# A change to a kernel

A Trainium2 kernel in raw Bass. Each change is traced through the code before it is run; then its result is given, and at the end why.

## The inputs

From the reference program:

~~~python
D_MODEL = 1024
BATCH = 1
SEQ = 256
DEPTH = 1
MEM_LEN = 256
HEAD_DIM = 64
LRU_WIDTH = D_MODEL // 2
LRU_BLOCKS = 8
LRU_BLOCK_W = LRU_WIDTH // LRU_BLOCKS
CONV_W = 4
LRU_C = 8.0
MOBA_HEADS = 4
MOBA_WIDTH = MOBA_HEADS * HEAD_DIM
MOBA_BLOCK = 256
MOBA_TOPK = 3
Q_CHUNK = 128
MEM_HEADS = 4
MEM_WIDTH = MEM_HEADS * HEAD_DIM
MIX_WIDTH = LRU_WIDTH + MOBA_WIDTH + MEM_WIDTH
IN_WIDTH = 2 * LRU_WIDTH + 3 * MOBA_WIDTH + MEM_WIDTH
D_FF = ((8 * D_MODEL // 3 + 127) // 128) * 128
NORM_EPS = 1e-6
DEPTH_2 = 2
CHUNK = 64
Q_BLOCK = 128
EPS = 1e-6
MAX_OFFSET = 4096
HG_HEADS = 4
HG_DK = 128
HG_DV = 128
HG_WIDTH = HG_HEADS * HG_DV
MLA_HEADS = 8
MLA_NOPE = 64
MLA_ROPE = 32
MLA_V = 64
MLA_Q_LORA = 384
MLA_KV_LORA = 256
MLA_DQK = MLA_NOPE + MLA_ROPE
MLA_WIDTH = MLA_HEADS * MLA_V
ROPE_BASE = 10000.0
N_EXPERTS = 16
N_GROUPS = 4
EXPERTS_PER_GROUP = N_EXPERTS // N_GROUPS
TOPK_GROUPS = 1
TOP_K = 2
D_EXPERT = 512
IN_COLS = int(sum(IN_SIZES))
_drawn_inputs = setup_inputs
def setup_inputs(seed=0):
    out = dict(first_inputs(seed))
    for name, value in second_inputs(seed + 1).items():
        if name != "x":
            out[name + "_2"] = value
    return out
def setup_inputs(seed=0):
    import zlib
    import numpy as np
    out = dict(_drawn_inputs(seed))
    spreads = {}
    factors = {'ffn1_norm': 3.167,
     'mix_norm': 4.784,
     'mem_norm': 8.0,
     'lru_a_b': 27.211,
     'lru_x_b': 21.348,
     'moba_q_norm': 6.528,
     'moba_k_norm': 4.124,
     'mem_q_norm': 5.165,
     'mem_k_norm': 8.0,
     'ffn2_norm': 3.191,
     'norm1_g_2': 4.068,
     'hg_lb_logits_2': 4.631,
     'hg_norm_g_2': 29.069,
     'q_norm_g_2': 21.704,
     'kv_norm_g_2': 19.268,
     'final_g_2': 8.724,
     'lru_conv_b': 3.359,
     'norm2_g_2': 8.0,
     'router_bias_2': 8.0}
    for name, (base, spread) in spreads.items():
        noise = np.random.default_rng([zlib.crc32(name.encode()), seed]).standard_normal(out[name].shape)
        drawn = base * np.exp(spread * noise) if base else spread * noise
        out[name] = __import__('jax').numpy.asarray(drawn.astype(out[name].dtype))
    for name, factor in factors.items():
        out[name] = (out[name] * factor).astype(out[name].dtype)
    return out
~~~

## The kernel

This version passes the check below. Parts that the changes do not touch are left out, as marked.

~~~python
from contextlib import ExitStack
import numpy as np
import concourse.bass as bass
from concourse import mybir
F32 = mybir.dt.float32
F32R = mybir.dt.float32r
I32 = mybir.dt.int32
U8 = mybir.dt.uint8
ALU = mybir.AluOpType
ACT = mybir.ActivationFunctionType
AX = mybir.AxisListType
P = 128
SEQ = 256
T = SEQ // P
D = 1024
KC = D // P
# ... lines 17 to 23 left out
HGH, DK = 4, 128
QL, KVL, ROPE, NOPE, MV = 384, 256, 32, 64, 64
MH = 8
DQK = NOPE + ROPE
NE, NG, EPG, DE = 16, 4, 4, 512
CHUNK = 64
FB = 256
RING = 6
TILE = 2048
# ... lines 33 to 36 left out
ADA = 6 * D
ADA_LOOP, ADA_EDGE = 1280, 512
ADA_OPS = 6 * KC
ARENA = 27200
PICKS = T * SEQ + P
# ... lines 42 to 50 stand in the diff
def ffn_pos(n, kind, c):
    if kind == "down":
        return 3 * n - 1 if c == n - 1 else 3 * c + 4
    off = {"gate": 0, "up": 1}[kind]
    return off if c == 0 else 3 * c - 1 + off
def build(nc, a):
    ctx = ExitStack()
    with ctx:
# ... lines 59 to 62 left out
        bank = [ctx.enter_context(nc.psum_tensor(f"bank{i}", [P, 512], F32)) for i in range(8)]
# ... lines 64 to 68 left out
        ring = sb("ring", [P, RING, TILE])
# ... lines 70 to 92 left out
        ranks = sb("ranks", [P, 3, NE])
# ... lines 94 to 96 left out
        fits = sb("fits", [P, 8], I32)
        by_slot = sb("by_slot", [P, 8])
        w_slot = by_slot[:, 0:1]
# ... lines 100 to 104 left out
        def view(at, *shape):
            n = int(np.prod(shape))
            assert at + n <= ARENA, (at, shape)
            v = arena[:, at:at + n]
            if len(shape) == 2:
                v = v.rearrange("p (a b) -> p a b", b=shape[1])
            if len(shape) == 3:
                v = v.rearrange("p (a b c) -> p a b c", b=shape[1], c=shape[2])
            if len(shape) == 4:
                v = v.rearrange("p (a b c d) -> p a b c d", b=shape[1], c=shape[2], d=shape[3])
            return v
# ... lines 116 to 185 left out
        tail_hi = rounded("tail_hi", 4096, 2, TILE)
# ... lines 187 to 191 left out
        h_full = tuple(z[:, :, :].rearrange("p a b -> p (a b)").rearrange("p (k s) -> p k s", k=4) for z in (small_a, small_b))
# ... lines 193 to 195 left out
        cb = view(0, NE, SEQ)
        sel = view(4096, NE, P)
        ep = view(6144, HGH * SEQ)
        combT = view(7168, SEQ)[0:NE, :]
        xg = view(0, KC, PICKS)
        xw_quarter = view(5120, KC, QUART)
        xw_half = view(5632, KC, HALF)
        xw_wide = view(6144, KC, P)
        key = view(7424, NE)
        own_key = view(7440, 1)
        own_off = view(7441, 1)
        own_rank = view(7442, 1)
        above = view(7456, NE)
        turned_order = view(7472, NE)
        order_i = view(7488, 2, NE).bitcast(I32)
        comb = view(7520, T, NE)
        combT_sparse = view(7552, SEQ)[0:NE, :]
        moe_hi = rounded("moe_hi", 10240, 3, TILE)
        xw_parts = (rounded("xw_hi", 25120, KC, P), rounded("xw_lo", 26144, KC, P))
# ... lines 215 to 220 left out
        posT = rounded("posT", 18432, SEQ)
        pos_bc = view(18688, NE, SEQ)
        pick = rounded("pick", 22784, T, PICKS)
        rt = dist[:, :, :].rearrange("p t (a b) -> p (t a) b", b=T * NE)
        slot_no = view(24064, T * NE)
        before = view(24096, P)
        slot_row = view(24224, PICKS)
        pick_own = view(24224, T, P)
        off_f = view(24880, 2, NE)
        own = view(24912, T * NE)
        own2 = view(24944, 3, T)
        fin = level_mask[:, :, :].rearrange("p a b -> p (a b)")
        sel_r = over("sel_r", hT_at, NE, P)
        hid, hidT_hi, hidT_lo = small_a[:, 1, :], hid_hi[:, 0, :], hid_hi[:, 1, :]
        hidT_half, hidT_quarter = small_b[:, 0, 0:SEQ], small_b[:, 0, 0:P]
        def slots_of(e):
            return P if e in WIDE else QUART if e in QUARTER else HALF
        acc = bank[0:4]
        IN_BANK = [bank[n] for n in (4, 5, 0, 1, 2, 3, 6, 7)]
        two = [b[:, :].rearrange("p (a c) -> p a c", a=2) for b in bank]
        rows, row_loads = {}, []
        def param(tile, name, ap, n):
            at = sum(v[2] for v in rows.values() if v[0] == tile)
            rows[name] = (tile, at, n)
            row_loads.append((tile, at, n, ap))
# ... lines 246 to 270 left out
        def col(name, i=0, n=1):
            tile, at, _ = rows[name]
            return pcol[:, tile, at + i:at + i + n]
        stream, place, total = [], {}, 0
# ... lines 275 to 334 left out
        ring_full = [sem(f"ring_full{i}") for i in range(RING)]
        tiles_used = sem("tiles_used")
        ada_full = [sem(f"ada_full{n}") for n in range(2)]
        block = ctx.enter_context(nc.Block())
        def slot_view(pos, kind):
            w = ring[:, pos % RING, :]
            if kind == 3 * QL:
                return w[:, 0:3 * QL].rearrange("p (k n) -> p k n", k=3)
            if kind in (512, 1024):
                return w.rearrange("p (k n) -> p k n", n=kind)
# ... lines 345 to 354 stand in the diff
                return FIRST.index(kind)
            if e == 1 and kind in FIRST[0:4]:
                return 6 + FIRST.index(kind)
            if kind in ("d0", "d1"):
                return 6 * NE - 2 + ("d0", "d1").index(kind) if e == NE - 1 else 10 + 6 * (e - 1) + ORDER.index(kind)
            return 10 + 6 * (e - 2) + ORDER.index(kind)
        def wide_tile(kind, e):
            return 6 * WIDE.index(e) + FIRST.index(kind)
# ... lines 363 to 382 left out
        def _(sp):
            sp.dma_start(x[:, :, :], a["x"][0].rearrange("(t p) d -> p t d", p=P)).then_inc(s["x_in"], 16)
            sp.wait_ge(s["zeroed"], 1)
            for tile_, at, n, ap in row_loads[1::3]:
                sp.dma_start(prow[at:at + n, tile_, :], ap).then_inc(s["rows_in_hw"], 16)
# ... lines 388 to 391 left out
            def load(pos, src, i=0, step=RING):
                if not (isinstance(i, int) and pos < RING):
                    sp.wait_ge(tiles_used, step * i + (pos - RING + 1))
                n, k = src.shape[2], src.shape[1]
                dst = ring[:, pos % RING, 0:n * k].rearrange("p (k n) -> p k n", k=k)
                sp.dma_start(dst, src).then_inc(ring_full[pos % RING], 16)
            for entry in stream:
# ... lines 399 to 402 left out
                if len(entry) == 4:
# ... lines 404 to 417 left out
                        load(pos + tile_of("g0", p), half(gate, e, 0), i, STEP)
                        load(pos + tile_of("g1", p), half(gate, e, 1), i, STEP)
                        load(pos + tile_of("u1", p), half(up, e, 1), i, STEP)
                    def down_up(p, e, e_before, i=0):
                        load(pos + tile_of("u0", p), half(up, e, 0), i, STEP)
                        load(pos + tile_of("d0", p - 1), down_half(e_before, 0), i, STEP)
                        load(pos + tile_of("d1", p - 1), down_half(e_before, 1), i, STEP)
# ... lines 425 to 428 left out
                    with sp.Fori(0, (NE - 4) // TURN) as i:
                        before_, wide = expert_at(1, i), expert_at(2, i)
# ... lines 431 to 482 left out
        def _(pool):
            done = [0]
            def link(ins):
                done[0] += 1
                ins.then_inc(s["pool_chain"], 1)
                pool.wait_ge(s["pool_chain"], done[0])
            pool.wait_ge(s["zeroed"], 1)
            for tile_, at, n, ap in row_loads[2::3]:
                pool.dma_start(prow[at:at + n, tile_, :], ap).then_inc(s["rows_in"], 16)
# ... lines 492 to 494 left out
            pool.affine_select(out=ident[:, :], in_=ident[:, :], compare_op=ALU.not_equal, fill=1.0,
                               base=0, pattern=[[-1, P]], channel_multiplier=1).then_inc(s["ident"], 1)
# ... lines 497 to 502 left out
            for t in range(T):
                ins = pool.affine_select(out=dist[:, t, :], in_=dist[:, t, :], compare_op=ALU.is_ge, fill=-NEG,
                                         base=t * P, pattern=[[-1, SEQ]], channel_multiplier=1)
# ... lines 506 to 523 left out
            pool.wait_ge(s["silu"], 2)
            row = dict(channel_multiplier=0, allow_small_or_imprecise_dtypes=True)
            pool.iota(ranks[:, 0, :], [[-1, NE]], base=NE, **row)
            pool.iota(ranks[:, 1, :], [[1, NE]], base=0, **row)
            link(pool.memset(ranks[:, 2, 0:1], float(NE - 1)))
            for column, n in ((half_col, HALF), (quarter_col, QUART)):
# ... lines 530 to 539 stand in the diff
            upper = []
            for n, L in enumerate(LEVELS[:-1]):
                upper.append(level_mask[:, n, :].rearrange("p (m two c) -> p m two c", two=2, c=L)[:, :, 1, :])
                ins = pool.memset(upper[n], 1.0)
            link(ins)
            for n, L in enumerate(LEVELS[:-1]):
                ins = pool.affine_select(out=upper[n], in_=upper[n], compare_op=ALU.is_ge, fill=0.0,
                                         base=0, pattern=[[-2 * L, P // (2 * L)], [0, L]], channel_multiplier=1)
            link(ins)
            for n, L in enumerate(LEVELS[:-1]):
                pool.affine_select(out=upper[n], in_=upper[n], compare_op=ALU.is_ge, fill=0.0,
                                   base=L - 1, pattern=[[2 * L, P // (2 * L)], [0, L]], channel_multiplier=-1)
            link(pool.memset(level_mask[:, 7, :], 0.0))
            pool.affine_select(out=level_mask[:, 7, :], in_=level_mask[:, 7, :], compare_op=ALU.not_equal, fill=1.0,
                               base=0, pattern=[[-1, P]], channel_multiplier=1).then_inc(s["patterns"], 1)
# ... lines 555 to 568 left out
        def _(act):
            A = act.activation
            def used(name):
                pos = place[name[0]] + name[1] if isinstance(name, tuple) else place[name]
                act.wait_ge(tiles_used, pos + 1)
# ... lines 574 to 576 left out
            def norm(run, event, count, split=None, rows_first=False):
                squares[0] += 1
                act.wait_ge(s[event], count)
# ... lines 580 to 598 left out
            def every_token(l):
                pos0 = place[f"moe.{l}"]
                def step(e, i=0):
                    act.wait_ge(tiles_used, RING * i + (pos0 + tile_of("g1", e) + 1))
# ... lines 603 to 629 left out
            def split(name, after=None, halves=(0, 1)):
                pos, j = place[name], split_no[name]
                act.wait_ge(ring_full[pos % RING], 16 * (pos // RING + 1))
                used(after or split_tiles[j - 2])
                for half in halves:
                    c = slice(half * TILE // 2, (half + 1) * TILE // 2)
                    A(mix_hi(name)[:, c], ring[:, pos % RING, c], ACT.Copy).then_inc(s["mix_hi"], 1)
            def ffn_begin(name, halves=(0, 1)):
                pos = place[name]
                act.wait_ge(ring_full[pos % RING], 16 * (pos // RING + 1))
                for half in halves:
                    c = slice(half * TILE // 2, (half + 1) * TILE // 2)
                    A(w_hi[:, 0, c], ring[:, pos % RING, c], ACT.Copy).then_inc(s["w_hi"], 1)
            def ffn(name, n, base, between=None):
                pos0 = place[name]
                def split(i, q):
                    act.wait_ge(ring_full[(pos0 + q) % RING], 16 * i + 16 * ((pos0 + q) // RING + 1))
                    if q >= 2:
                        act.wait_ge(tiles_used, RING * i + (pos0 + q - 1))
                    for half in range(2):
                        c = slice(half * TILE // 2, (half + 1) * TILE // 2)
                        A(w_hi[:, q % 2, c], ring[:, (pos0 + q) % RING, c], ACT.Copy).then_inc(s["w_hi"], 1)
                def silu(i, c):
                    p = c % 2
                    act.wait_ge(tiles_used, RING * i + (pos0 + ffn_pos(n, "gate", c) + 1))
                    if base + c >= 2:
                        act.wait_ge(s["hidden"], 2 * i + (base + c - 1))
                    A(small_a[:, p, :], bank[4 + 2 * p][:, :], ACT.Silu).then_inc(s["silu"], 1)
                def hidden(i, c):
                    act.wait_ge(s["product"], 2 * i + (base + c + 1))
# ... lines 660 to 679 left out
            def sparse(l):
                pos0 = place[f"moe.{l}"]
                def consumed(kind, e, i=0):
                    act.wait_ge(tiles_used, STEP * i + (pos0 + tile_of(kind, e) + 1))
# ... lines 684 to 691 stand in the diff
                def expert_input(k):
# ... lines 693 to 702 stand in the diff
                    if e in WIDE:
                        A(pick_own, pick[:, :, bass.ds(off, P)].bitcast(F32), ACT.Copy).then_inc(s["pick_own"], 1)
                        A(xw_parts[0][:, :, :], xg[:, :, bass.ds(off, P)], ACT.Copy)
                        A(xw_wide, xg[:, :, bass.ds(off, P)], ACT.Copy).then_inc(s["wide_in"], 1)
                    else:
                        n = slots_of(e)
                        A(pick_own.rearrange("p t (a s) -> p t a s", s=n),
                          pick[:, :, bass.ds(off, n)].bitcast(F32).unsqueeze(2).broadcast_to([P, T, P // n, n]),
                          ACT.Copy).then_inc(s["pick_own"], 1)
                        A(xw_quarter if e in QUARTER else xw_half, xg[:, :, bass.ds(off, n)], ACT.Copy).then_inc(s["narrow_in"], 1)
                def silu(e, i=0):
                    n = 4 * slots_of(e)
                    consumed("g1", e, i)
                    if e:
                        act.wait_ge(s["m_prod"], TURN * i + (NE * l + e))
                    A(small_a[:, 0, 0:n], bank[4][:, 0:n], ACT.Silu).then_inc(s["m_silu"], 1)
                def hid_high(e, i=0):
                    act.wait_ge(s["m_hidT"], TURN * i + (NE * l + e + 1))
                    if e in WIDE:
                        A(hidT_hi, bank[4][:, :], ACT.Copy).then_inc(s["m_hid_hi"], 1)
                    else:
                        A(hidT_quarter if e in QUARTER else hidT_half, bank[4][:, 0:4 * slots_of(e)], ACT.Copy).then_inc(s["m_hid_hi"], 1)
                def ye_high(e, i=0):
                    consumed("d1", e, i)
                    if e:
                        act.wait_ge(s["scattered"], TURN * i + (NE * l + e))
                    if e in WIDE:
                        for half in range(2):
                            ins = A(ye_parts[:, 0, half * 512:(half + 1) * 512], bank[6 + half][:, :], ACT.Copy)
                    elif e in QUARTER:
                        ins = A(ye_quarter, bank[6][:, 0:SEQ], ACT.Copy)
                    else:
                        ins = A(ye_half, bank[6][:, :], ACT.Copy)
                    ins.then_inc(s["ye_hi"], 1)
                def pos_copies(b):
                    for n in range(4):
                        act.wait_ge(s["pos_bc"], 8 * l + 4 * b + n + 1)
                        A(pos_bc[:, 8 * b + 2 * n:8 * b + 2 * n + 2, :], two[n], ACT.Copy).then_inc(s["pos_out"], 1)
                def wide(e, i=0):
                    hi("g0", e, i)
                    ye_high(e - 1, i)
                    hi("g1", e, i)
                    hi("u1", e, i)
                    window(e + 1, i)
# ... lines 747 to 793 stand in the diff
                for r in rows_:
                    ins = A(dst[:, r, :], src(r), ACT.Exp, bias=stat[:, 4, r:r + 1], scale=scale,
                            accum_out=stat[:, 5, r:r + 1])
                return ins
            def gain(name, off=0):
                return lambda k: col(name, off + k)
            act.wait_ge(s["zeroed"], 1)
            for tile_, at, n, ap in row_loads[0::3]:
                act.dma_start(prow[at:at + n, tile_, :], ap).then_inc(s["rows_in_hw"], 16)
# ... lines 803 to 890 left out
            for l in range(LAYERS):
# ... lines 892 to 1007 left out
                        ins.then_inc(s["mT_act"], 1)
                split(f"w_out3.{l}", after=f"br_a1.{l}")
                norm(next(roots), "x", 7 + 4 * l, rows_first=True)
                turn(6 + 2 * l, hT, lambda k: modp[:, 1, k:k + 1], lambda k: modp[:, 0, k:k + 1])
# ... lines 1012 to 1023 stand in the diff
                    sparse(l)
                with act.Else():
                    every_token(l)
                    if l < LAYERS - 1:
# ... lines 1028 to 1031 left out
        def _(pe):
            mm, tr = pe.matmul, pe.transpose
            def landed(pos, i=0):
                pe.wait_ge(ring_full[pos % RING], 16 * i + 16 * (pos // RING + 1))
# ... lines 1036 to 1049 left out
            def by_feature(name, out, x_lo, turned=None):
# ... lines 1051 to 1062 left out
                ins.then_inc(tiles_used, 1)
            def by_token(name, out, x_lo):
# ... lines 1065 to 1071 left out
                ins.then_inc(tiles_used, 1)
            def rows_parts(name, l_parts, out, start, stop, half_done=None):
# ... lines 1074 to 1084 left out
                ins.then_inc(tiles_used, 1)
            def mem_product(name, out):
# ... lines 1087 to 1095 left out
                ins.then_inc(tiles_used, 1)
# ... lines 1097 to 1108 left out
            def every_token(l):
                pos0 = place[f"moe.{l}"]
                def rows(kind, e, out, kh, i=0):
                    at = pos0 + tile_of(kind, e)
# ... lines 1113 to 1140 left out
            def ffn(name, n, base, turned):
                pos0 = place[name]
                h_parts = (hT_hi, hT_lo)
                hid_parts = (hid_hi, hid_lo)
                def parts(i, q, kind):
                    pe.wait_ge(s["w_lo"], RING * i + (3 * base + q + 1))
                    return ring_tile(w_hi, q, kind), ring_tile(w_lo, pos0 + q, kind)
                def first(i, c, early=False):
                    p = c % 2
                    if base + c >= 2:
                        pe.wait_ge(s["hidden"], 2 * i + (base + c - 1))
                    for b, kind in enumerate(("gate", "up")):
# ... lines 1153 to 1163 left out
                        ins.then_inc(tiles_used, 1)
                def second(i, c, start=False, stop=False):
                    pe.wait_ge(s["hidden"], 2 * i + (base + c + 1))
# ... lines 1167 to 1176 left out
                    ins.then_inc(tiles_used, 1)
# ... lines 1178 to 1192 left out
            def sparse(l):
                pos0 = place[f"moe.{l}"]
                W6 = 6 * len(WIDE)
                def gather():
# ... lines 1197 to 1199 left out
                    for k in range(KC):
                        for n, (hl, t) in enumerate(((0, 0), (0, 1), (1, 0), (1, 1))):
                            ins = mm(IN_BANK[k][:, :], xn_parts[hl][:, t, k * P:(k + 1) * P], pick[:, t, 0:2 * SEQ],
                                     start=n == 0, stop=n == 3)
                        ins.then_inc(s["gathered"], 1)
                def parts(kind, e, n, i):
                    j = wide_tile(kind, e)
                    pe.wait_ge(s["moe_lo"], 6 * i + (W6 * l + j + 1))
                    return ring_tile(moe_hi, j, n), ring_tile(w_lo, pos0 + tile_of(kind, e), n)
                def whole(kind, e, n, i):
                    at = pos0 + tile_of(kind, e)
                    pe.wait_ge(ring_full[at % RING], 16 * TURN * i + 16 * (at // RING + 1))
# ... lines 1212 to 1232 stand in the diff
                            ins = mm(out[:, :], xw_parts[xp][:, 4 * kh + k, 0:P], w[wp][:, k, :],
                                     start=kh == 0 and k == 0 and m == 0, stop=kh == 1 and k == 3 and m == 2)
                    ins.then_inc(tiles_used, 1)
                def weights(e, i=0):
                    if e:
                        pe.wait_ge(s["pick_own"], TURN * i + ((NE - 1) * l + e))
                        if e - 1 in WIDE:
                            pe.wait_ge(s["m_hid_lo"], i + (len(WIDE) * l + WIDE.index(e - 1) + 1))
                        else:
# ... lines 1242 to 1251 stand in the diff
                    if e not in WIDE:
                        if e in QUARTER:
                            for kh, kind in enumerate(("d0", "d1")):
                                w = whole(kind, e, 1024, i)
                                for kk in range(2):
                                    for c in range(4):
                                        ins = mm(bank[6][c * QUART:(c + 1) * QUART, 0:SEQ],
                                                 hidT_quarter[:, (2 * kh + kk) * QUART:(2 * kh + kk + 1) * QUART],
                                                 w[:, kk, c * SEQ:(c + 1) * SEQ], start=kh == 0 and kk == 0, stop=kh == 1 and kk == 1)
                                ins.then_inc(tiles_used, 1)
                            return
                        h = hidT_half.rearrange("p (j s) -> p j s", j=2)
                        for kh, kind in enumerate(("d0", "d1")):
# ... lines 1265 to 1269 left out
                            ins.then_inc(tiles_used, 1)
                        return
                    pe.wait_ge(s["m_hid_lo"], i + (len(WIDE) * l + WIDE.index(e) + 1))
                    h = [z.rearrange("p (k s) -> p k s", k=4) for z in (hidT_hi, hidT_lo)]
                    for kh, kind in enumerate(("d0", "d1")):
# ... lines 1275 to 1280 left out
                        ins.then_inc(tiles_used, 1)
                def scatter(e, i=0, first=False, last=False):
                    pe.wait_ge(s["put"], TURN * i + (NE * l + e + 1))
                    pe.wait_ge(s["ye_hi"], TURN * i + (NE * l + e + 1))
                    if e in WIDE:
                        pe.wait_ge(s["ye_lo"], i + (len(WIDE) * l + WIDE.index(e) + 1))
                    if e in QUARTER:
                        for n in range(2):
# ... lines 1289 to 1295 left out
                            if n == 0:
                                ins.then_inc(s["put_round"], 1)
                                pe.wait_ge(s["put_round"], i + (len(QUARTER) * l + QUARTER.index(e) + 1))
# ... lines 1299 to 1313 left out
                def turn_hidden(e, i=0):
                    pe.wait_ge(s["m_prod"], TURN * i + (NE * l + e + 1))
# ... lines 1316 to 1318 left out
                def spread(b):
                    for n in range(4):
                        if b:
                            pe.wait_ge(s["pos_out"], 8 * l + n + 1)
# ... lines 1323 to 1326 left out
                def gate_up(e, i=0):
                    pe.wait_ge(s["w_slot"], TURN * i + (NE * l + e + 1))
# ... lines 1329 to 1496 left out
            for l in range(LAYERS):
# ... lines 1498 to 1543 left out
                def mla_scores(part):
                    for h in (range(MH), range(4), range(4, MH))[part]:
                        t, keys = (1, SEQ) if part else (0, P)
                        at = (h % 4 if part else h) * keys
# ... lines 1548 to 1620 left out
                for h in range(MH):
                    o, at = (h % 2) * MV, (h // 2 % 2) * SEQ
# ... lines 1623 to 1705 left out
        def _(v):
            done = [0]
            def link(ins):
                done[0] += 1
                ins.then_inc(s["dve_chain"], 1)
                v.wait_ge(s["dve_chain"], done[0])
            ts, tt, stt, cp = v.tensor_scalar, v.tensor_tensor, v.scalar_tensor_tensor, v.tensor_copy
# ... lines 1713 to 1763 left out
            def every_token(l):
                pos0 = place[f"moe.{l}"]
                def step(e, i=0):
                    v.wait_ge(s[f"full_act.{l}"], i + (e + 2))
                    v.wait_ge(tiles_used, RING * i + (pos0 + tile_of("u1", e) + 1))
# ... lines 1769 to 1804 left out
            def ffn_begin(name, base):
                slot = place[name] % RING
                for half in range(2):
                    v.wait_ge(s["w_hi"], 6 * base + half + 1)
# ... lines 1809 to 1811 left out
            def ffn(name, n, base, between=()):
                pos0 = place[name]
                def split(i, q):
                    for half in range(2):
                        v.wait_ge(s["w_hi"], 2 * RING * i + (2 * (3 * base + q) + half + 1))
# ... lines 1817 to 1820 left out
                def product(i, c):
                    p = c % 2
                    v.wait_ge(s["silu"], 2 * i + (base + c + 1))
                    v.wait_ge(tiles_used, RING * i + (pos0 + ffn_pos(n, "up", c) + 1))
                    tt(small_a[:, p, :], small_a[:, p, :], bank[5 + 2 * p][:, :], M).then_inc(s["product"], 1)
                def hidden(i, c):
                    p = c % 2
                    v.wait_ge(s["hid_hi"], 2 * i + (base + c + 1))
                    tt(hid_lo[:, p, :], small_a[:, p, :], hid_hi[:, p, :].bitcast(F32), ALU.subtract).then_inc(s["hidden"], 1)
# ... lines 1830 to 1873 left out
            def sparse(l):
                pos0 = place[f"moe.{l}"]
                def lo(kind, e, i=0):
                    slot, j = (pos0 + tile_of(kind, e)) % RING, wide_tile(kind, e)
                    for half in range(2):
                        v.wait_ge(s["moe_hi"], 12 * i + (12 * len(WIDE) * l + 2 * j + half + 1))
                        c = slice(half * TILE // 2, (half + 1) * TILE // 2)
                        ins = tt(w_lo[:, slot, c], ring[:, slot, c], moe_hi[:, j % 3, c].bitcast(F32), ALU.subtract)
                    ins.then_inc(s["moe_lo"], 1)
                def expert_input(k):
# ... lines 1884 to 1896 stand in the diff
                    cp(w_slot, bank[4][:, 0:1]).then_inc(s["w_slot"], 1)
                def product(e, i=0):
                    n = 4 * slots_of(e)
                    v.wait_ge(s["w_slot"], TURN * i + (NE * l + e + 1))
                    v.wait_ge(s["m_silu"], TURN * i + (NE * l + e + 1))
                    v.wait_ge(tiles_used, STEP * i + (pos0 + tile_of("u1", e) + 1))
                    stt(hid[:, 0:n], small_a[:, 0, 0:n], w_slot, bank[5][:, 0:n], M, M).then_inc(s["m_prod"], 1)
                def hid_low(e, i=0):
                    v.wait_ge(s["m_hid_hi"], TURN * i + (NE * l + e + 1))
                    tt(hidT_lo, bank[4][:, :], hidT_hi.bitcast(F32), ALU.subtract).then_inc(s["m_hid_lo"], 1)
                def puts(e, i=0):
                    if e:
                        v.wait_ge(s["scattered"], TURN * i + (NE * l + e))
                    else:
                        v.wait_ge(s["pos_out"], 8 * l + 8)
                    out, slots = (put[:, :], slot_col) if e in WIDE else (put_narrow, quarter_col if e in QUARTER else half_col)
                    ts(out, pos_bc[:, bass.ds(TURN * i + e, 1), :], slots, None, ALU.is_equal).then_inc(s["put"], 1)
                def ye_low(e, i=0):
                    v.wait_ge(s["ye_hi"], TURN * i + (NE * l + e + 1))
                    for half in range(2):
                        c = slice(half * 512, (half + 1) * 512)
                        ins = tt(ye_parts[:, 1, c], bank[6 + half][:, :], ye_parts[:, 0, c].bitcast(F32), ALU.subtract)
                    ins.then_inc(s["ye_lo"], 1)
                def wide(e, i=0):
                    weights(e, i)
                    puts(e - 1, i)
                    lo("g0", e, i)
                    lo("g1", e, i)
                    lo("u1", e, i)
# ... lines 1926 to 1955 stand in the diff
                cp(posT[0:NE, :], bank[0][0:NE, 0:SEQ]).then_inc(s["posT"], 1)
                cp(combT_sparse, bank[0][0:NE, SEQ:2 * SEQ]).then_inc(s["posT"], 1)
# ... lines 1958 to 1978 stand in the diff
                halves[0] += 1
                for t in range(T):
                    if t:
                        whole_done()
                    else:
                        v.wait_ge(s["acc_half"], halves[0])
                    for half in range(2):
                        xs = x[:, t, half * 512:(half + 1) * 512]
                        ins = stt(xs, out[2 * t + half][:, :], scale, xs, M, AD)
# ... lines 1988 to 2003 left out
            def modulation(l):
# ... lines 2005 to 2009 left out
                stt(modc[:, l, 32:40], modc[:, l, 32:40], 1.0, col("n2", 8 * l, 8), AD, M).then_inc(s["mod"], 1)
# ... lines 2011 to 2200 left out
            for l in range(LAYERS):
# ... lines 2202 to 2275 left out
                def span(n, L):
# ... lines 2277 to 2285 left out
                    else:
# ... lines 2287 to 2289 left out
                        wide = lambda z: z.broadcast_to([P, HGH, CHUNK])
# ... lines 2291 to 2387 left out
                tt(oaT_parts[1][:, :, :], oaT[:, :, :], oaT_parts[0][:, :, :].bitcast(F32), ALU.subtract).then_inc(s["oaT_lo"], 1)
# ... lines 2389 to 2458 left out
                link(stt(r(12), r(10), 2 * NEG, r(9), M, AD))
# ... lines 2460 to 2464 left out
                link(v.reciprocal(mx, mx))
                tt(r(15), r(13), mx.unsqueeze(2).broadcast_to([P, T, NE]), M).then_inc(s["combine"], 1)
                v.wait_ge(s["counts"], run)
                rows3 = lambda z: z.rearrange("p (t e) -> p t e", t=T)
                count = bank[1][:, 2 * NE:3 * NE]
# ... lines 2470 to 2483 stand in the diff
                v.tensor_reduce(own2[:, 0, :], rows3(own), AX.X, ALU.max)
                link(v.tensor_reduce(own2[:, 1, :], rows3(own), AX.X, AD))
                link(tt(own2[:, 2, :], own2[:, 1, :], own2[:, 0, :], ALU.subtract))
                for t in range(T):
                    ins = ts(pick[:, t, :], slot_row, own2[:, 0, t:t + 1], None, ALU.is_equal)
                link(ins)
                for t in range(T):
                    ins = stt(pick[:, t, :], slot_row, own2[:, 2, t:t + 1], pick[:, t, :].bitcast(F32), ALU.is_equal, AD)
# ... lines 2492 to 2497 left out
                ts(turned_order, ranks[:, 2, :], own_rank, None, ALU.is_equal).then_inc(s["routed"], 1)
# ... lines 2499 to 2501 left out
                v.wait_ge(s["fits"], run)
# ... lines 2503 to 2545 left out
~~~

## The check

Each version is built for the chip and then run in the instruction-level simulator with its race detector on. The run must end, and the outputs must be finite and agree with the reference within bounds. A version can fail by a data race, a semaphore race, a deadlock, NaN or inf, wrong values, a read of memory that it has not written, or a refusal by the build. The simulator fills memory that was never written with NaN and refuses most reads of bytes that still belong to an earlier tile. The race detector takes semaphore waits and drains, with what follows from them, as order. Queue order serves between TensorE's matmuls and transposes, except in the row-tile case below; on another engine it does not order a compute instruction's write after an earlier compute instruction's read, whatever the distance. It also counts as data races, when nothing orders them, two engines on one PSUM bank and 32-partition quadrant, reads included; two matmuls from different row tiles of one tiling mode into one bank and quadrant; and two Pool instructions in which different Q7 cores both read or both write the same 16 partitions, the cores being counted from each operand's start partition. A wait on an engine's compute instruction covers its earlier compute instructions. Most reads of SBUF or PSUM bytes last written under another tensor's name are refused, padding included.

## Change 1, to the kernel above

~~~diff
--- before.py
+++ after.py
@@ -42,9 +42,9 @@
 ORDER = ("u0", "d0", "d1", "g0", "g1", "u1")
 FIRST = ("u0", "g0", "g1", "u1", "d0", "d1")
 HALF, QUART = P // 2, P // 4
-WIDE = (0, 2, 5, 8, 11, 14)
-NARROW = tuple(p for p in range(NE) if p not in WIDE)
-QUARTER = (3, 6, 9, 12, 15)
+WIDE = (3, 6, 9, 12)
+NARROW = tuple(p for p in range(1, NE) if p not in WIDE)
+QUARTER = (2, 5, 8, 11, 14, 15)
 N_HALF = len(NARROW) - len(QUARTER)
 TURN = 3
 STEP = 6 * TURN
@@ -345,10 +345,10 @@
             return w[:, 0:KC * kind].rearrange("p (k n) -> p k n", k=KC)
         MIX_STEP = dict(lru_xb=1, qkn=2, qk_dve=3, mem_pT_out=4, lru_m2=5, mix_lru=6)
         SLOT_COUNTS = dict(
-            act=(("xg_act", KC // 2), ("moe_hi", 12 * len(WIDE) - 4), ("pick_own", NE - 1),
-                 ("wide_in", len(WIDE) + 1), ("narrow_in", len(NARROW)), ("m_silu", NE), ("m_hid_hi", NE), ("ye_hi", NE), ("pos_out", NE // 2)),
+            act=(("xg_act", KC // 2), ("moe_hi", 12 * len(WIDE)), ("pick_own", NE - 1),
+                 ("wide_in", len(WIDE)), ("narrow_in", len(NARROW)), ("m_silu", NE), ("m_hid_hi", NE), ("ye_hi", NE), ("pos_out", NE // 2)),
             pe=(("gathered", KC), ("pos_turned", 2), ("pos_bc", NE // 2), ("w_psum", NE), ("m_hidT", NE), ("scattered", NE), ("put_round", len(QUARTER))),
-            v=(("xg_dve", KC // 2), ("moe_lo", 6 * len(WIDE)), ("wide_lo", len(WIDE) + 1), ("posT", 4), ("w_slot", NE),
+            v=(("xg_dve", KC // 2), ("moe_lo", 6 * len(WIDE)), ("wide_lo", len(WIDE)), ("posT", 4), ("w_slot", NE),
                ("m_prod", NE), ("m_hid_lo", len(WIDE)), ("put", NE), ("ye_lo", len(WIDE))))
         def tile_of(kind, e):
             if e == 0:
@@ -530,10 +530,12 @@
                 for g in range(P // n):
                     link(pool.iota(column[g * n:(g + 1) * n, :], [[0, 1]], base=0, channel_multiplier=1,
                                    allow_small_or_imprecise_dtypes=True))
-            n_wide = len(WIDE) - 1
+            n_wide = len(WIDE)
             pool.memset(ranks[:, 2, 1:2], float(n_wide))
-            for p, first in ((2, 0), (3, n_wide + N_HALF), (4, n_wide + 1)):
-                pool.iota(ranks[:, 2, p::TURN], [[1, len(range(p, NE, TURN))]], base=first, **row)
+            for p, first in ((2, n_wide + N_HALF), (3, 0), (4, n_wide + 1)):
+                ins = pool.iota(ranks[:, 2, p::TURN], [[1, len(range(p, NE, TURN))]], base=first, **row)
+            link(ins)
+            pool.memset(ranks[:, 2, NE - 1:NE], float(NE - 2))
             pool.memset(level_mask[:, 0:7, :], 0.0)
             link(pool.memset(chunk_seg[:, :], 1.0))
             pool.memset(chunk_seg[:, :].rearrange("p (m c) -> p m c", c=CHUNK)[:, :, 0:1], 0.0)
@@ -684,8 +686,10 @@
                 def hi(kind, e, i=0):
                     at, j = pos0 + tile_of(kind, e), wide_tile(kind, e)
                     act.wait_ge(ring_full[at % RING], 16 * TURN * i + 16 * (at // RING + 1))
-                    if j >= 3:
-                        consumed(FIRST[(j - 3) % 6], WIDE[(j - 3) // 6], i)
+                    if j % 6 >= 3:
+                        consumed(FIRST[j % 6 - 3], e, i)
+                    else:
+                        act.wait_ge(tiles_used, STEP * i + (pos0 + tile_of(FIRST[j % 6 + 3], e) + 1 - STEP))
                     for half in range(2):
                         c = slice(half * TILE // 2, (half + 1) * TILE // 2)
                         A(moe_hi[:, j % 3, c], ring[:, at % RING, c], ACT.Copy).then_inc(s["moe_hi"], 1)
@@ -693,10 +697,6 @@
                     act.wait_ge(s["gathered"], KC * l + k + 1)
                     A(xg[:, k, 0:2 * SEQ], IN_BANK[k][:, :], ACT.Identity, scale=modp[:, 1, k:k + 1],
                       bias=modp[:, 0, k:k + 1]).then_inc(s["xg_act"], 1)
-                def first_input(kh):
-                    act.wait_ge(s["xg_act"], (KC // 2) * l + 2 * kh + 2)
-                    act.wait_ge(s["xg_dve"], (KC // 2) * l + 2 * kh + 2)
-                    A(xw_parts[0][:, 4 * kh:4 * kh + 4, :], xg[:, 4 * kh:4 * kh + 4, 0:P], ACT.Copy).then_inc(s["wide_in"], 1)
                 def window(e, i=0):
                     off = act.value_load(order_i[0:1, 1, bass.ds(TURN * i + e, 1)], min_val=0, max_val=T * SEQ)
                     act.wait_ge(s["w_psum"], TURN * i + (NE * l + e))
@@ -747,47 +747,38 @@
                     silu(e, i)
                     hi("d0", e, i)
                     hid_high(e, i)
-                def narrow_behind_wide(e, i=0):
+                def half_behind_wide(e, i=0):
                     hi("d1", e - 1, i)
+                    ye_high(e - 1, i)
+                    window(e + 1, i)
+                    silu(e, i)
+                    hid_high(e, i)
+                def quarter(e, i=0):
                     ye_high(e - 1, i)
                     if e < NE - 1:
                         window(e + 1, i)
                     silu(e, i)
+                    if e + 1 in WIDE:
+                        hi("u0", e + 1, i)
                     hid_high(e, i)
-                def narrow_behind_narrow(e, i=0):
-                    ye_high(e - 1, i)
-                    window(e + 1, i)
-                    silu(e, i)
-                    hi("u0", e + 1, i)
-                    hid_high(e, i)
-                for k in (0, 2):
+                for k in (0, 2, 4, 6):
                     expert_input(k)
-                first_input(0)
-                for k in (4, 6):
-                    expert_input(k)
-                first_input(1)
-                act.wait_ge(s["gathered"], KC * (l + 1))
-                hi("g1", 0)
-                hi("u1", 0)
                 act.wait_ge(s["order"], l + 1)
                 window(1)
                 silu(0)
-                hi("d0", 0)
                 pos_copies(0)
                 hid_high(0)
-                hi("d1", 0)
                 pos_copies(1)
                 ye_high(0)
                 window(2)
                 silu(1)
-                hi("u0", 2)
                 hid_high(1)
                 with act.Fori(0, (NE - 4) // TURN) as i:
-                    wide(2, i)
-                    narrow_behind_wide(3, i)
-                    narrow_behind_narrow(4, i)
-                wide(14)
-                narrow_behind_wide(15)
+                    quarter(2, i)
+                    wide(3, i)
+                    half_behind_wide(4, i)
+                quarter(14)
+                quarter(15)
                 ye_high(15)
             def softmax_exp(event, run, src, dst, rows_, scale):
                 act.wait_ge(s[event], run)
@@ -1012,12 +1003,6 @@
                 A(xn_parts[0][:, :, :], xn[:, :, :], ACT.Copy).then_inc(s["xn_hi"], 1)
                 act.wait_ge(s["logits"], run)
                 A(rt[:, 0, :], bank[2][:, 0:T * NE], ACT.Sigmoid).then_inc(s["scores"], 1)
-                for q in range(2):
-                    at = place[f"moe.{l}"] + q
-                    act.wait_ge(ring_full[at % RING], 16 * (at // RING + 1))
-                    for half in range(2):
-                        c = slice(half * TILE // 2, (half + 1) * TILE // 2)
-                        A(moe_hi[:, q, c], ring[:, at % RING, c], ACT.Copy).then_inc(s["moe_hi"], 1)
                 act.wait_ge(s["fits"], run)
                 fits_ = act.value_load(fits[0:1, 0:1], min_val=0, max_val=1)
                 with act.If(fits_):
@@ -1212,21 +1197,20 @@
                     return ring_tile(ring, at, n)
                 def rows(kind, e, out, kh, i=0):
                     if e not in WIDE:
-                        n = NARROW.index(e)
-                        pe.wait_ge(s["narrow_in"], 2 * i + (len(NARROW) * l + n + 1))
+                        if e:
+                            pe.wait_ge(s["narrow_in"], 2 * i + (len(NARROW) * l + NARROW.index(e) + 1))
+                        else:
+                            pe.wait_ge(s["xg_act"], (KC // 2) * l + 2 * kh + 2)
+                            pe.wait_ge(s["xg_dve"], (KC // 2) * l + 2 * kh + 2)
                         w = whole(kind, e, 512, i)
-                        m, xw = slots_of(e), xw_quarter if e in QUARTER else xw_half
+                        m, xw = slots_of(e), xw_quarter if e in QUARTER else xw_half if e else xg[:, :, 0:HALF]
                         for k in range(4):
                             for c in range(P // m):
                                 ins = mm(out[c * m:(c + 1) * m, 0:4 * m], xw[:, 4 * kh + k, :],
                                          w[:, k, c * 4 * m:(c + 1) * 4 * m], start=kh == 0 and k == 0, stop=kh == 1 and k == 3)
                         ins.then_inc(tiles_used, 1)
                         return
-                    if e:
-                        n = WIDE.index(e)
-                        pe.wait_ge(s["wide_lo"], i + ((len(WIDE) + 1) * l + n + 2))
-                    else:
-                        pe.wait_ge(s["wide_lo"], (len(WIDE) + 1) * l + kh + 1)
+                    pe.wait_ge(s["wide_lo"], i + (len(WIDE) * l + WIDE.index(e) + 1))
                     w = parts(kind, e, 512, i)
                     for k in range(4):
                         for m, (xp, wp) in enumerate(PARTS):
@@ -1242,10 +1226,11 @@
                             pe.wait_ge(s["m_hid_hi"], TURN * i + (NE * l + e))
                     for t in range(T):
                         if e:
-                            p, c = pick_own[:, t, :], comb[:, t, bass.ds(TURN * i + e, 1)]
+                            ins = mm(bank[4][:, 0:1], pick_own[:, t, :], comb[:, t, bass.ds(TURN * i + e, 1)], start=t == 0, stop=t == T - 1)
                         else:
-                            p, c = pick[:, t, 0:P].bitcast(F32), rt[:, 15, t * NE:t * NE + 1]
-                        ins = mm(bank[4][:, 0:1], p, c, start=t == 0, stop=t == T - 1)
+                            for c in range(2):
+                                ins = mm(bank[4][c * HALF:(c + 1) * HALF, 0:1], pick[:, t, 0:HALF].bitcast(F32),
+                                         rt[:, 15, t * NE:t * NE + 1], start=t == 0, stop=t == T - 1)
                     ins.then_inc(s["w_psum"], 1)
                 def down(e, i=0):
                     pe.wait_ge(s["m_hid_hi"], TURN * i + (NE * l + e + 1))
@@ -1884,13 +1869,8 @@
                     v.wait_ge(s["gathered"], KC * l + k + 1)
                     ts(xg[:, k, 0:2 * SEQ], IN_BANK[k][:, :], modp[:, 1, k:k + 1], modp[:, 0, k:k + 1], M, AD)\
                         .then_inc(s["xg_dve"], 1)
-                def first_input(kh):
-                    v.wait_ge(s["wide_in"], (len(WIDE) + 1) * l + kh + 1)
-                    v.wait_ge(s["xg_dve"], (KC // 2) * l + 2 * kh + 2)
-                    c = slice(4 * kh, 4 * kh + 4)
-                    tt(xw_parts[1][:, c, :], xg[:, c, 0:P], xw_parts[0][:, c, :].bitcast(F32), ALU.subtract).then_inc(s["wide_lo"], 1)
                 def wide_input(e, i=0):
-                    v.wait_ge(s["wide_in"], i + ((len(WIDE) + 1) * l + WIDE.index(e) + 2))
+                    v.wait_ge(s["wide_in"], i + (len(WIDE) * l + WIDE.index(e) + 1))
                     tt(xw_parts[1][:, :, :], xw_wide, xw_parts[0][:, :, :].bitcast(F32), ALU.subtract).then_inc(s["wide_lo"], 1)
                 def weights(e, i=0):
                     v.wait_ge(s["w_psum"], TURN * i + (NE * l + e + 1))
@@ -1926,30 +1906,24 @@
                     product(e, i)
                     lo("d0", e, i)
                     hid_low(e, i)
-                def narrow_behind_wide(e, i=0):
+                def half_behind_wide(e, i=0):
                     weights(e, i)
                     lo("d1", e - 1, i)
                     puts(e - 1, i)
                     ye_low(e - 1, i)
                     product(e, i)
-                def narrow_behind_narrow(e, i=0):
+                def quarter(e, i=0):
                     weights(e, i)
                     puts(e - 1, i)
-                    wide_input(e + 1, i)
+                    if e + 1 in WIDE:
+                        wide_input(e + 1, i)
                     product(e, i)
-                    lo("u0", e + 1, i)
-                lo("u0", 0)
-                for k in (1, 3):
+                    if e + 1 in WIDE:
+                        lo("u0", e + 1, i)
+                for k in (1, 3, 5, 7):
                     expert_input(k)
-                lo("g0", 0)
-                first_input(0)
-                for k in (5, 7):
-                    expert_input(k)
-                first_input(1)
                 weights(0)
                 order_row(bank[6])
-                lo("g1", 0)
-                lo("u1", 0)
                 v.wait_ge(s["routed"], 3 * l + 3)
                 cp(sel_r[0:NE, :, :], turned_order[0:NE, :].unsqueeze(2).broadcast_to([NE, NE, P])).then_inc(s["posT"], 1)
                 v.wait_ge(s["pos_turned"], 3 * l + 2)
@@ -1958,21 +1932,15 @@
                 v.wait_ge(s["pos_turned"], 3 * l + 3)
                 cp(comb.rearrange("p t e -> p (t e)"), bank[7][:, 0:T * NE]).then_inc(s["posT"], 1)
                 product(0)
-                lo("d0", 0)
-                hid_low(0)
-                lo("d1", 0)
                 weights(1)
                 puts(0)
-                ye_low(0)
-                wide_input(2)
                 product(1)
-                lo("u0", 2)
                 with v.Fori(0, (NE - 4) // TURN) as i:
-                    wide(2, i)
-                    narrow_behind_wide(3, i)
-                    narrow_behind_narrow(4, i)
-                wide(14)
-                narrow_behind_wide(15)
+                    quarter(2, i)
+                    wide(3, i)
+                    half_behind_wide(4, i)
+                quarter(14)
+                quarter(15)
                 puts(NE - 1)
             halves = [0]
             def add_to_x(scale, whole_done, out=acc):
@@ -2470,14 +2438,14 @@
                 most = rt[:, 5, 0:8]
                 v.max(most, count[:, 1:NE])
                 link(v.tensor_tensor_scan(off_f[:, 0, :], ones[:, 0:NE], count, 0.0, M, AD))
-                tt(rt[:, 5, 8:9], most[:, 0:1], count[:, 0:1], ALU.max)
+                tt(rt[:, 5, 8:9], most[:, len(WIDE):len(WIDE) + 1], count[:, 0:1], ALU.max)
                 ts(rt[:, 5, 16:16 + NE - 1], count[:, 1:NE], float(QUART), None, ALU.is_gt)
                 link(tt(off_f[:, 1, :], off_f[:, 0, :], count, ALU.subtract))
                 v.tensor_reduce(rt[:, 5, 10:11], rt[:, 5, 16:16 + NE - 1], AX.X, AD)
-                ts(rt[:, 5, 9:10], rt[:, 5, 8:9], float(P), None, ALU.is_le)
+                ts(rt[:, 5, 9:10], most[:, 0:1], float(P), None, ALU.is_le)
                 link(stt(rows3(own), rows3(bank[1][:, 0:2 * NE]), 1.0, off_f[:, 1:2, :].broadcast_to([P, T, NE]), AD, AD))
-                link(stt(rt[:, 5, 11:12], rt[:, 5, 10:11], float(len(WIDE) - 1 + N_HALF), rt[:, 5, 9:10], ALU.is_le, M))
-                stt(fits[:, 0:1], most[:, len(WIDE) - 1:len(WIDE)], float(HALF), rt[:, 5, 11:12], ALU.is_le, M).then_inc(s["fits"], 1)
+                link(stt(rt[:, 5, 11:12], rt[:, 5, 10:11], float(len(WIDE) + N_HALF), rt[:, 5, 9:10], ALU.is_le, M))
+                stt(fits[:, 0:1], rt[:, 5, 8:9], float(HALF), rt[:, 5, 11:12], ALU.is_le, M).then_inc(s["fits"], 1)
                 stt(key[:, 1:NE], count[:, 1:NE], float(NE), rank[:, 1:NE], M, AD)
                 tt(own, own, rt[:, 14, :], M)
                 link(stt(slot_no, bank[1][:, 0:2 * NE], 1.0, rt[:, 14, :], AD, M))
~~~

### Trace

1. Hunks in order.
- Constants: WIDE=(3,6,9,12), NARROW=(1,2,4,5,7,8,10,11,13,14,15), QUARTER=(2,5,8,11,14,15), N_HALF=5.
- SLOT_COUNTS: `moe_hi` 48, `wide_in` and `wide_lo` 4.
- Pool: `ranks[:, 2, :]` gets new bases, a link and a memset of column 15.
- ACT `hi`: new reuse wait for the three `moe_hi` slots. ACT `first_input` goes.
- ACT schedule: quarter, wide, half in the loop, then `quarter(14)`, `quarter(15)`.
- ACT preamble before the If, four `moe_hi` increments, goes.
- PE `rows`: place 0 multiplies `xg[:, :, 0:HALF]`. PE `weights(0)`: two 64-partition column tiles in bank 4.
- DVE: `first_input` and the place-0 `lo` calls go; the schedule mirrors ACT's.
- DVE `fits`: new thresholds in `rt[:, 5, ...]`.

2. Place-to-rank map. Column 0 holds 15 and column 1 holds 4. The iota at p=2 fills 2,5,8,11,14 with 9..13. The one at p=3 fills 3,6,9,12,15 with 0..4, and p=4 fills 4,7,10,13 with 5..8. The memset then puts 14 in column 15. Every rank 0..15 appears once. The memset overlaps the p=3 iota, and `link(ins)` on the later p=4 iota waits for both.

3. Fits. Ranks 0..3 need at most 128: `most[:, 0:1] <= P`. Rank 4 and expert 0 need at most 64: `most[:, 4:5]` maxed with `count[:, 0:1]`. Ranks 9 and up need at most 32: the number above 32 must be <= 4+5=9. Reads of `most` follow `link(v.tensor_tensor_scan(...))`, and columns 8, 9 and 10 are all behind a link before use. The thresholds match the map.

4. Does the `moe_hi` count line up? ACT issues u0(3) in `quarter(2)`; g0, g1, u1, d0 in `wide(3)`; d1 in `half_behind_wide(4)`. That is FIRST order, 12 increments a turn, and 4 turns give 48. DVE waits `12*i + (48*l + 2*j + half + 1)` with j=0..5. It matches, and with the preamble gone the other branch's 48 matches too.

5. Slot reuse in `moe_hi`. u1(3) is j=3, slot 0, and waits for u0(3) consumed. u0(3) waits for pos0+21+1-18 = pos0+4, already met by place 0's tiles, so there is no deadlock. At i=1 u0(6) waits for pos0+22, which is u1(3) at tile 21, the previous user of slot 0. The removed `gathered` wait is covered as well: pos0+4 follows the gather in PE's in-order matmuls.

6. Place 0 on PE. `rows` waits `xg_act` and `xg_dve` for 4l+2 (kh=0) or 4l+4 (kh=1). ACT writes k=0,2,4,6 and DVE k=1,3,5,7, so all four k of each half are covered. These same waits also say the gather banks have been read, which `wide_lo` used to imply. Operands are F32 in SBUF, outputs are bank partitions 0:64 and 64:128, legal column tiles. `weights(0)` writes both halves of bank 4 column 0, so `w_slot` is fully written.

7. `narrow_in`: place 2 is index 1 (value 2), place 4 index 2 (3), place 5 index 1 with i=1 (2+2=4), place 14 value 10, place 15 value 11. ACT's windows run in place order. `put_round` indices 0..3 in the loop, 4 for 14 and 5 for 15 are consistent.

8. Reuse of the input buffers. `window` waits only `w_psum >= TURN*i + (NE*l + e)` before it overwrites `xw_quarter`, `xw_half` or `xw_wide`. Is each buffer's former reader finished?
- `xw_half`, window(4): called after `hi("u1", 3)`, which waited for u0(3), tile 16. Place 1's last row tile is 9. Covered.
- `xw_quarter`, window(5): `ye_high(3)` waited for d1(3), tile 24, past u1(2) at tile 15. Covered.
- `xw_quarter`, window(15): the former reader is place 14 itself, since 14 and 15 are now both in QUARTER. This pair needs its own look.

9. Window(15) traced. `quarter(14)` runs `ye_high(13)`, then `window(15)`, then `silu(14)`. `ye_high(13)` waits for d1(13), tile 10+72+2=84. Place 14's g0, g1 and u1 are tiles 85, 86 and 87, so this wait precedes them. The window's own wait is `w_psum >= 16l+15`, met when PE `weights(14)` completes. PE `gate_up(14)` starts with `pe.wait_ge(s["w_slot"], ... 14+1)`, and DVE raises `w_slot` only after it has waited for that same `w_psum` of 15. The window's release therefore comes before gate_up(14)'s matmuls.

10. What do those matmuls read? `rows` with e=14 takes `xw_quarter` and its only input wait is `narrow_in >= 11l+10`, which window(14) gave. ACT's `A(xw_quarter if e in QUARTER else xw_half, xg[...])` for place 15 writes the same 256 columns at arena 5120. The first ACT wait that names place 14's tiles, `consumed("g1", 14)`, is inside `silu(14)`, after the write. Nothing orders the write after the reads by g0, g1 and u1(14). The body of `gate_up` is left out, but an earlier read of g0 is ruled out by bank 4: the gate result can only go there after `w_slot` has been copied.

11. Could another wait close it? `pick_own` is protected by `w_psum`, but the input buffer has a different reader. The old schedule alternated wide, quarter and half, so neighbours never shared a buffer.

12. Other neighbours of 14 and 15. `hid_high(15)` follows g1(15) at tile 92, past d1(14) at 90, so `hidT_quarter` is safe. `ye_high(15)` waits for 15 scatters, which frees `ye_quarter`. `puts(14)` waits for 14 scatters.

13. Weighing. Counters, place map and place 0 hold. The unordered ACT write of `xw_quarter` against PE reads for place 14 is present on every schedule that takes the sparse branch. Whether the drawn counts take that branch cannot be computed here. If they do, the race detector should report it; mixed values would be only a consequence. The forecast is a data race.

Verdict before the run: it fails with a data race (chance of passing: 8 in 100).

### Result

The version failed with a data race.

~~~text
RaceCondition: Single-core race (core 0)
WRITE(sb_arena) without proper synchronization with prior op READ(sb_arena) which is PE instruction #5767, but this WRITE is only synchronized with PE instructions through #5763.
Prior Instruction I-6983 :  PE Matmult out=[dt.float32@bank4_set+49152:[[512, 32], [1, 128]]] in=[dt.float32@sb_ring_set+6528:[[12288, 128], [1, 128]], dt.float32@sb_arena_set+5120:[[27200, 128], [1, 32]]] start_tensor_calc=True stop_tensor_calc=False tile_size=(128, 32) tile_position=(0, 96) 
Current Instruction I-2184 : ACT Activation out=[dt.float32@sb_arena_set+5120:[[27200, 128], [1, 256]]] in=[dt.float32@sb_arena_set:R[Activation_tmp_2182][[27200, 128], [640, 8], [1, 32]], 0, 1, 0] func=ActivationFunctionType.Copy  update:S[narrow_in]++1
~~~

## Trying a fix

Step 10 found this fault. The ACT write at `sb_arena` 5120 is `window(15)` filling `xw_quarter`. PE #5767, column tile 96, is a first-k matmul of g0(14); #5763 is the last matmul of d1(13), which the wait in `ye_high(13)` covers. The write must wait for u1(14).

~~~diff
--- before.py
+++ after.py
@@ -757,4 +757,6 @@
                     ye_high(e - 1, i)
                     if e < NE - 1:
+                        if e + 1 in QUARTER:
+                            consumed("u1", e, i)
                         window(e + 1, i)
                     silu(e, i)
~~~

u1(14), tile 87, is the last reader of `xw_quarter` for place 14, after u0, g0 and g1, so its count covers them all. Only `quarter(14)` gains the wait. PE likely reaches u1(14) without `silu(14)` or the next window, and u0(15), tile 88, comes later, so a deadlock is unlikely. No count or space changes. The remaining risk is a later fault around place 15 or in left-out PE lines that this race hid. Chance of passing: 85 in 100.

The patched version passed the check.

The run confirms that this wait makes the version pass; it does not identify places by number, and the patched version was not run on a chip. Placing #5763 in d1(13) and #5767 in g0(14) partly rests on left-out lines. The patch cures the fault. It gives up the overlap of `window(15)` with place 14's input matmuls and holds `silu(14)` until u1(14). The guarded window could instead follow `silu(14)`.

## Why change 1 failed

The rule comes from the message and from the Trainium skill's architecture overview: engines run in parallel, and unsynchronised access to the same memory is a real hazard. Before the change, `xw_quarter` was last read for place 12 when `wide(14)` called `window(15)`, behind `ye_high(13)`. A chip could feed place 15's tokens to place 14's matmuls; not run.

The trace in hindsight. The forecast was right, by the real cause. Steps 9 and 10 decided it, and both hold. Recounting gives the same tiles, the same `moe_hi` total of 48 and the same rank map.

The result settles step 13's doubt about whether the drawn counts take the sparse branch. It also fits step 10's inference about the gate matmul into bank 4, though the message prints no place. Step 4's remark on the other branch rested on left-out lines, as did step 10's view of the `gate_up` body. The trace named no second fault, and the patched version showed none.

To carry over. When a change reorders size classes that share staging buffers, list each buffer's consecutive users, and for every adjacent pair check that the write is ordered, by a wait of its own or by what follows from earlier waits, after the previous user's last read, including the places peeled off after the loop.
